# A change to a kernel

A Trainium2 kernel in Tile. Each change is traced through the code before it is run; then its result is given, and at the end why.

## The inputs

From the reference program:

~~~python
D_MODEL = 1024
BATCH = 1
SEQ = 1024
DEPTH = 1
N_MIXERS = 3
RMS_EPS = 1e-6
BLOCK = 128
NEG = -1e30
SWA_HEAD_DIM = 64
SWA_HEADS = D_MODEL // SWA_HEAD_DIM
SWA_KV_HEADS = SWA_HEADS // 8
SWA_GROUP = SWA_HEADS // SWA_KV_HEADS
WINDOW = 128
SB_HEAD_DIM = 64
SB_HEADS = D_MODEL // SB_HEAD_DIM
RET_QK_DIM = 256
RET_HEADS = D_MODEL // RET_QK_DIM
RET_V_DIM = 2 * RET_QK_DIM
D_FF = 4 * D_MODEL
N_A = len(range(0, DEPTH, N_MIXERS))
N_B = len(range(1, DEPTH, N_MIXERS))
N_C = len(range(2, DEPTH, N_MIXERS))
kernel_name = "hybrid_swa_stickbreak_retnet_trunk"
_drawn_inputs = setup_inputs
def setup_inputs(seed: int = 0) -> dict:
    key = jax.random.key(seed)
    ks = jax.random.split(key, 16)
    def dense(k, shape):
        return jax.random.normal(k, shape, jnp.float32) * (shape[-2] ** -0.5)
    def gain(k, shape):
        return 1.0 + 0.02 * jax.random.normal(k, shape, jnp.float32)
    swa_qkv_dim = (SWA_HEADS + 2 * SWA_KV_HEADS) * SWA_HEAD_DIM
    ret_in_dim = 2 * RET_HEADS * RET_QK_DIM + 2 * RET_HEADS * RET_V_DIM
    return {
        "x": jax.random.normal(ks[0], (BATCH, SEQ, D_MODEL), jnp.float32),
        "attn_norm": gain(ks[1], (DEPTH, D_MODEL)),
        "mlp_norm": gain(ks[2], (DEPTH, D_MODEL)),
        "final_norm": gain(ks[3], (D_MODEL,)),
        "swa_w_qkv": dense(ks[4], (N_A, D_MODEL, swa_qkv_dim)),
        "swa_sinks": 0.5 * jax.random.normal(ks[5], (N_A, SWA_HEADS), jnp.float32),
        "swa_w_o": dense(ks[6], (N_A, SWA_HEADS * SWA_HEAD_DIM, D_MODEL)),
        "sb_w_qkv": dense(ks[7], (N_B, D_MODEL, 3 * SB_HEADS * SB_HEAD_DIM)),
        "sb_w_o": dense(ks[8], (N_B, SB_HEADS * SB_HEAD_DIM, D_MODEL)),
        "ret_w_in": dense(ks[9], (N_C, D_MODEL, ret_in_dim)),
        "ret_w_o": dense(ks[10], (N_C, RET_HEADS * RET_V_DIM, D_MODEL)),
        "mlp_w_up": dense(ks[11], (DEPTH, D_MODEL, D_FF)),
        "mlp_w_down": dense(ks[12], (DEPTH, D_FF, D_MODEL)),
    }
def setup_inputs(seed=0):
    import zlib
    import numpy as np
    out = dict(_drawn_inputs(seed))
    spreads = {}
    factors = {'attn_norm': 5.903, 'mlp_norm': 8.462, 'final_norm': 26.979, 'swa_sinks': 82.082}
    for name, (base, spread) in spreads.items():
        noise = np.random.default_rng([zlib.crc32(name.encode()), seed]).standard_normal(out[name].shape)
        drawn = base * np.exp(spread * noise) if base else spread * noise
        out[name] = __import__('jax').numpy.asarray(drawn.astype(out[name].dtype))
    for name, factor in factors.items():
        out[name] = (out[name] * factor).astype(out[name].dtype)
    return out
~~~

## The kernel

This version passes the check below. Parts that the changes do not touch are left out, as marked.

~~~python
import numpy as np
import concourse.bass as bass
import concourse.tile as tile
from concourse import mybir
F32 = mybir.dt.float32
F32R = mybir.dt.float32r
I32 = mybir.dt.int32
AF = mybir.ActivationFunctionType
ALU = mybir.AluOpType
AX = mybir.AxisListType
PSUM = bass.MemoryType.PSUM
P = 128
T = 1024
DM = 1024
KT = DM // P
H = 16
HD = 64
NB = T // P
DFF = 4096
NG = DFF // (2 * P)
EPS = 1e-6
WARM = 9
Q0 = 4
RATE = 5.05
SCALE = HD ** -0.5
class Ordered:
    def __init__(self, tc, engine):
        self.tc, self.engine, self.ordered, self.prev = tc, engine, False, None
    def __getattr__(self, name):
        method = getattr(self.engine, name)
        def emit(*args, **kw):
            ins = method(*args, **kw)
            if self.ordered and self.prev is not None:
                self.tc.add_manual_dep(
                    ins.ins, self.prev,
                    mybir.DependencyInfo(mybir.DependencyClass.NoSync, mybir.DependencyReason.DATA), reason="order")
            self.prev = ins.ins.name if self.ordered else None
            return ins
        return emit
class Item:
    def __init__(self, first, second):
        self.steps = [first, second] if first else [second]
    def run(self):
        while self.steps:
            self.steps.pop(0)()
def trunk(tc, xT, gains, wqkv, wo, wup, wdn, bias_d, sinks_d, ident_d, mask_d, outT):
    nc = tc.nc
    v, s, g, pe = (Ordered(tc, e) for e in (nc.vector, nc.scalar, nc.gpsimd, nc.tensor))
    const = tc.alloc_tile_pool(name="const", bufs=1)
    big = tc.alloc_tile_pool(name="big", bufs=1)
    pmm = tc.alloc_tile_pool(name="pmm", bufs=2, space=PSUM)
    def atile(dt, name):
        return big.tile([P, 1024], dt, tag="A", name=name, bufs=16)
    def qtile(dt, name):
        return big.tile([P, 1024], dt, tag="Q", name=name, bufs=8)
    def otile(dt, name):
        return big.tile([P, 1024], dt, tag="O", name=name, bufs=6)
    def wtile(dt, name):
        return big.tile([P, 1024], dt, tag="W", name=name, bufs=6)
    def rtile(name):
        return big.tile([P, 1024], F32, tag="R", name=name, bufs=3)
    def mmtile(name):
        return pmm.tile([P, 512], F32, tag="mm", name=name)
    ident = const.tile([P, P], F32, name="ident")
    ones = const.tile([P, P], F32, name="ones")
    mask = const.tile([P, P], I32, name="mask")
    gn = const.tile([P, 3, KT], F32, name="gn")
    sinks = const.tile([P, KT, 4], F32, name="sinks")
    rq = const.tile([P, NB], F32, name="rq")
    eps = const.tile([P, 1], F32, name="eps")
    v.memset(ones, 1.0)
    v.memset(eps, EPS)
    def mm(out, lhsT, rhs, start, stop, **kw):
        pe.matmul(out, lhsT=lhsT, rhs=rhs, start=start, stop=stop, **kw)
    def tr(out, in_):
        pe.transpose(out, in_, ident)
    def wsplit(raw, hi, lo, sl):
        s.copy(hi[:, sl], raw[:, sl])
        v.tensor_tensor(lo[:, sl], raw[:, sl], hi[:, sl].bitcast(F32), op=ALU.subtract)
    def wload(src, alloc, name):
        raw = rtile(f"{name}_r")
        nc.sync.dma_start(raw, src)
        hi = alloc(F32R, f"{name}_h")
        lo = alloc(F32R, f"{name}_l")
        wsplit(raw, hi, lo, slice(0, 1024))
        return hi, lo
    def mm3(ps, w, x, sl, first, last):
        wh, wl = w
        xh, xl = x
        mm(ps, wh, xh[:, sl], first, False)
        mm(ps, wh, xl[:, sl], False, False)
        mm(ps, wl, xh[:, sl], False, last)
    def wsl(w, i):
        return w[0][:, i * P:(i + 1) * P], w[1][:, i * P:(i + 1) * P]
    def colsum(ps, sq, n, first, last):
        for b in range(n):
            mm(ps[:, b:b + 1], sq[:, b * P:(b + 1) * P], ones[:, 0:1], first and b == 0, last and b == n - 1,
               skip_group_check=True)
    def rstd(ps, n, name):
        st = const.tile([P, 4, NB], F32, tag="st", name=f"{name}_st", bufs=3)
        var, y0, b_, y = (st[:, i, 0:n] for i in range(4))
        s.activation(y, ps[:, 0:n], AF.Sqrt, bias=eps, scale=1.0 / DM)
        v.tensor_scalar(var, ps[:, 0:n], 1.0 / DM, EPS, op0=ALU.mult, op1=ALU.add)
        v.reciprocal(y0, y)
        v.tensor_tensor(b_, y0, y0, op=ALU.mult)
        v.scalar_tensor_tensor(b_, b_, -0.5, var, op0=ALU.mult, op1=ALU.mult)
        v.scalar_tensor_tensor(y, b_, 1.5, y0, op0=ALU.add, op1=ALU.mult)
        return y
    def diag(rn, b0, n, dg):
        v.tensor_tensor(dg[:, 0:n * P].rearrange("p (b c) -> p b c", b=n), ident.unsqueeze(1).to_broadcast([P, n, P]),
                        rn[:, b0:b0 + n].unsqueeze(2).to_broadcast([P, n, P]), op=ALU.mult)
    def bcast(n, ps, dg):
        mm(ps[:, 0:n * P], ones, dg[:, 0:n * P], True, True)
    att = tc.alloc_tile_pool(name="att", bufs=1)
    patt = tc.alloc_tile_pool(name="patt", bufs=1, space=PSUM)
    pe.ordered = True
    s.activation(rq, ones[:, 0:NB], AF.Square)
    warm = patt.tile([P, 512], F32, tag="pt", name="warm")
    for i in range(WARM):
        mm(warm[:, 0:P], ones, ones, True, True)
    def small(tag, name):
        return patt.tile([P, 512], F32, tag=tag, name=name)
    xg = []
    psk = patt.tile([P, 4, 256], F32, tag="S", name="psk", bufs=2)
    psv = patt.tile([P, 4, 256], F32, tag="S", name="psv", bufs=2)
# ... lines 126 to 128 left out
    HALVES = (slice(0, 512), slice(512, 1024))
    wkv = [(rtile(f"{n}_r"), wtile(F32R, f"{n}_h"), wtile(F32R, f"{n}_l")) for n in ("wk", "wv")]
    def kvpart(i, sl):
        raw, hi, lo = wkv[i]
        nc.sync.dma_start(raw[:, sl], wqkv[8 + i][:, sl])
        wsplit(raw, hi, lo, sl)
    xr = [qtile(F32, f"xr{k}") for k in range(KT)]
    sqs = {0: ssq}
    def squares(k):
        if k:
            sqs[k] = big.tile([P, 1024], F32, tag="PP", name=f"sq{k}", bufs=4)
        s.activation(sqs[k], xr[k], AF.Square)
        if 0 < k < 5:
            g.tensor_tensor(ssq, ssq, sqs[k], op=ALU.add)
        if k > 5:
            v.tensor_tensor(sqs[5], sqs[5], sqs[k], op=ALU.add)
        if k == KT - 1:
            v.tensor_tensor(ssq, ssq, sqs[5], op=ALU.add)
# ... lines 147 to 149 left out
        xh = atile(F32R, f"xh{k}")
        xl = atile(F32R, f"xl{k}")
        for sl in HALVES if k == 0 else (slice(0, 1024),):
# ... lines 153 to 159 left out
        for ka, sl in ((1, slice(256, 512)), (2, slice(512, 1024))):
# ... lines 161 to 175 left out
        for ps, w in ((psk, wkv[0]), (psv, wkv[1])):
# ... lines 177 to 181 left out
    qst, o_t, live, wts = {}, {}, {}, {}
# ... lines 183 to 185 left out
    jobs = [("q", m) for m in range(KT)] + [("o", mp) for mp in range(4)]
    def item(queue, first, second):
        it = Item(first, second)
        queue.append(it)
        return it
    def misc(n, any_=True):
        while later:
            it = later.pop(0)
            if it.steps:
                it.steps.pop(0)()
        while n and (evq or (any_ and prq)):
            it = (evq or prq).pop(0)
            if it.steps:
                it.steps.pop(0)()
                later.append(it)
                n -= 1
    def flush(items):
        for it in items:
            it.run()
    def prepare(j):
        if j >= len(jobs) or j in wts:
            return
        kind, m = jobs[j]
        raw = rtile(f"w{j}_r")
        nc.sync.dma_start(raw, wqkv[m] if kind == "q" else wo[0, m])
        hi, lo = wtile(F32R, f"w{j}_h"), wtile(F32R, f"w{j}_l")
        wts[j] = (hi, lo, [item(
            prq, lambda sl=sl: s.copy(hi[:, sl], raw[:, sl]),
            lambda sl=sl: v.tensor_tensor(lo[:, sl], raw[:, sl], hi[:, sl].bitcast(F32), op=ALU.subtract))
            for sl in HALVES])
# ... lines 216 to 249 left out
                    def hi_part(ps=ps, sl=sl, a=a, b=b):
                        s.copy(a[0:64, sl], ps[0:64])
                        s.copy(b[64:128, sl], ps[64:128])
                    def lo_part(ps=ps, sl=sl, a=a, b=b):
                        v.tensor_tensor(a[64:128, sl], ps[0:64], a[0:64, sl].bitcast(F32), op=ALU.subtract)
                        v.tensor_tensor(b[0:64, sl], ps[64:128], b[64:128, sl].bitcast(F32), op=ALU.subtract)
# ... lines 256 to 263 left out
    def fill(n):
        for _ in range(n):
            if next(filler, 0) == 0:
                return False
        return True
    def u_sinks(u):
        pr, b = divmod(u, 4)
        if b == 0:
            bias = att.tile([P, 2, P], F32, tag="bias", name=f"bias{pr}", bufs=2)
            nc.sync.dma_start(bias, bias_d[pr])
            live["bias", pr] = bias
        t = att.tile([P, 4, P + 1], F32, tag="t", name=f"t{u}", bufs=4)
        sm = att.tile([P, 3, 4], F32, tag="sm", name=f"sm{u}", bufs=4)
        live["t", u], live["sm", u] = t, sm
        g.tensor_copy(t[:, :, P:P + 1], sinks[:, pr].unsqueeze(2))
        if b == 0:
            g.memset(t[:, 0:2, 0:P], -1e30)
    def u_scores(u):
        pr, b = divmod(u, 4)
        kg = pr // 4
        S = patt.tile([P, 4, 256], F32, tag="S", name=f"S{u}", bufs=2)
# ... lines 285 to 295 left out
    def u_take(u):
        b = u % 4
        S, tm = live["S", u], live["t", u][:, :, 0:P]
        if b:
            s.copy(tm, S[:, :, 0:P])
            v.copy_predicated(tm, mask_b, S[:, :, P:2 * P])
        else:
            s.copy(tm[:, 2:4], S[:, 2:4, 0:P])
            v.copy_predicated(tm[:, 0:2], mask_b[:, 0:2], S[:, 0:2, 0:P])
            v.copy_predicated(tm[:, 2:4], mask_b[:, 2:4], S[:, 2:4, P:2 * P])
    def u_bias(u):
        pr, b = divmod(u, 4)
        tm = live["t", u][:, :, 0:P]
        for bl in range(2):
            n = 2 * b + bl
            v.scalar_tensor_tensor(tm[:, 2 * bl:2 * bl + 2], tm[:, 2 * bl:2 * bl + 2], rq[:, n:n + 1],
                                   live["bias", pr], op0=ALU.mult, op1=ALU.add)
    def u_max(u):
        v.tensor_reduce(live["sm", u][:, 0], live["t", u], axis=AX.X, op=ALU.max, negate=True)
    def u_exp(u, slots):
        t, sm = live["t", u], live["sm", u]
        for i in slots:
            s.activation(t[:, i], t[:, i], AF.Exp, bias=sm[:, 0, i:i + 1], accum_out=sm[:, 1, i:i + 1])
    def u_norm(u):
        tm, sm = live["t", u][:, :, 0:P], live["sm", u]
        v.reciprocal(sm[:, 2], sm[:, 1])
        g.tensor_tensor(tm, tm, sm[:, 2].unsqueeze(2).to_broadcast([P, 4, P]), op=ALU.mult)
    def u_transpose(u):
        t = live["t", u]
        pt = patt.tile([P, 512], F32, tag="pt", name=f"pt{u}")
        for i in range(4):
            tr(pt[:, i * P:(i + 1) * P], t[:, i, 0:P])
        live["pt", u] = pt
    def u_split(u):
        pt = live["pt", u]
        hl = att.tile([P, 2, 512], F32R, tag="hl", name=f"hl{u}", bufs=2)
        live["hl", u] = hl
        s.copy(hl[:, 0], pt)
        v.tensor_tensor(hl[:, 1], pt, hl[:, 0].bitcast(F32), op=ALU.subtract)
    def u_masks(u):
        hl = live["hl", u]
        cp = []
        for nm_, co, op_ in (("cur", 1, ALU.is_ge), ("prv", -1, ALU.is_gt)):
            m_ = big.tile([P, 1024], F32R, tag="PP", name=f"{nm_}{u}", bufs=4).rearrange("p (a c) -> p a c", a=2)
            g.affine_select(out=m_.rearrange("p a (h q) -> p (a h) q", h=4),
                            in_=hl.bitcast(F32).rearrange("p a (h q) -> p (a h) q", h=4),
                            pattern=[[0, 8], [co, P]], compare_op=op_, fill=0.0,
                            base=0, channel_multiplier=-co)
            cp.append(m_)
        live["cp", u] = cp
    def u_values(u):
# ... lines 347 to 349 left out
        pv = patt.tile([P, 2, 2, P], F32, tag="pv", name=f"pv{u}")
# ... lines 351 to 360 left out
    def u_low(u):
        pv = live["pv", u]
        c = att.tile([P, 256], F32, tag="c", name=f"c{u}", bufs=2).rearrange("p (a q) -> p a q", a=2)
        live["c", u] = c
        s.copy(c[0:64], pv[64:128, :, 0])
        s.copy(c[64:128], pv[0:64, :, 1])
    def u_sum(u):
        pv, c = live["pv", u], live["c", u]
        for hd in range(2):
            rows = slice(hd * 64, hd * 64 + 64)
            v.tensor_tensor(c[rows], pv[rows, :, hd], c[rows], op=ALU.add)
    def u_high(u):
        pr, b = divmod(u, 4)
        if b == 0:
            alloc = otile if pr < 3 else ktile if pr == 3 else wtile if pr == 4 else atile
            o_t[pr] = (alloc(F32R, f"oh{pr}"), alloc(F32R, f"ol{pr}"))
        s.copy(o_t[pr][0][:, b * 256:b * 256 + 256], live["c", u].rearrange("p a q -> p (a q)"))
    def u_rest(u):
        pr, b = divmod(u, 4)
        hi, lo = (x[:, b * 256:b * 256 + 256] for x in o_t[pr])
        v.tensor_tensor(lo, live["c", u].rearrange("p a q -> p (a q)"), hi.bitcast(F32), op=ALU.subtract)
    def ktile(dt, name):
        return big.tile([P, 1024], dt, tag="K", name=name, bufs=4)
    prepare(0)
    prepare(1)
    misc(4)
    dg1 = [otile(F32, f"dg1_{hf}") for hf in range(2)]
    for hf in range(2):
        diag(rn, hf * 4, 4, dg1[hf])
    v.tensor_scalar(rq, rn, SCALE, None, op0=ALU.mult)
    kf, vT = otile(F32, "kf"), otile(F32, "vT")
    s.copy(vT, psv)
    fill(Q0)
    for hf in range(2):
        ps = small(("pv", "pt")[hf], f"n1_{hf}")
        bcast(4, ps, dg1[hf])
        s.copy(rbc[:, HALVES[hf]], ps)
        v.tensor_tensor(kf[:, HALVES[hf]], psk[:, HALVES[hf]], rbc[:, HALVES[hf]], op=ALU.mult)
    def kprep(kg, queue):
        kh = big.tile([P, 1024], F32R, tag="K", name=f"kh{kg}", bufs=4)
        kl = big.tile([P, 1024], F32R, tag="K", name=f"kl{kg}", bufs=4)
        src = slice(kg * 64, kg * 64 + 64)
        oth = slice(64 - kg * 64, 128 - kg * 64)
        def one(sl):
            s.copy(kh[src, sl], kf[src, sl])
            s.copy(kh[oth, sl], kh[src, sl].bitcast(F32))
        def two(sl):
            v.tensor_tensor(kl[src, sl], kf[src, sl], kh[src, sl].bitcast(F32), op=ALU.subtract)
            v.tensor_copy(kl[oth, sl], kl[src, sl].bitcast(F32))
        KH.append(kh)
        KL.append(kl)
        return [item(queue, lambda sl=sl: one(sl), lambda sl=sl: two(sl)) for sl in HALVES]
    def vprep(n):
        ps = small(("pt", "pv")[n % 2], f"vt{n}")
        tr(ps[:, 0:P], vT[:, n * P:(n + 1) * P])
        vv = att.tile([P, 2, 2, 64], F32R, name=f"vv{n}")
        pv_ = ps[:, 0:P].rearrange("p (g d) -> p g d", g=2)
        s.activation(vv[:, :, 0], pv_, AF.Copy, scale=rn[:, n:n + 1])
        v.scalar_tensor_tensor(vv[:, :, 1], pv_, rn[:, n:n + 1], vv[:, :, 0].bitcast(F32),
                               op0=ALU.mult, op1=ALU.subtract)
        VV.append(vv)
    flush(kprep(0, []))
    fill(8 - Q0)
# ... lines 424 to 427 left out
    NU = 4 * KT
# ... lines 429 to 431 left out
    for e in (v, s, g):
        e.ordered = True
    due = 0.0
    for i in range(-2, NU + 2):
        n3 = [0, 0, 0]
        for x in range(3):
            due += RATE / 3
            n3[x] = int(due)
            due -= n3[x]
        on = lambda u: 0 <= u < NU
        if on(i + 2):
            u_scores(i + 2)
        if on(i - 2):
            u_sum(i - 2)
        if on(i + 1):
            u_exp(i + 1, (0, 1))
        misc(1, False)
        fill(n3[0])
        if on(i + 2):
# ... lines 451 to 469 left out
        fill(n3[1])
        misc(1 + (len(prq) > 2))
        if on(i - 1):
            u_values(i - 1)
            u_low(i - 1)
        misc(1, False)
        fill(n3[2])
        if on(i + 3) and i + 3 > 2:
            u_sinks(i + 3)
    while fill(1):
        misc(1)
    misc(100)
    for e in (v, s, g):
        e.ordered = False
    patt.release()
    att.release()
    mlp = tc.alloc_tile_pool(name="mlp", bufs=1)
    dram = tc.alloc_tile_pool(name="dram", bufs=1, space=bass.MemoryType.DRAM)
    pml = tc.alloc_tile_pool(name="pml", bufs=1, space=PSUM)
    BANKS = {"X": 3, "Z": 1, "Y": 2}
    def bank(tag, name):
        if tag == "mm":
            return mmtile(name)
        return pml.tile([P, 512], F32, tag=tag, name=name, bufs=BANKS[tag])
    def pptile(dt, name):
        return big.tile([P, 1024], dt, tag="PP", name=name, bufs=4)
    def two(tile_):
        return tile_.rearrange("p (a c) -> p a c", a=2)
    def temp(name):
        return mlp.tile([P, 2, 512], F32, tag="t4", name=name, bufs=6)
    def sqtile(name):
        return mlp.tile([P, 512], F32, tag="sq", name=name, bufs=4)
    def split1(src, alloc, name):
        t = two(alloc(F32R, name))
        s.copy(t[:, 0], src)
        v.tensor_tensor(t[:, 1], src, t[:, 0].bitcast(F32), op=ALU.subtract)
        return t[:, 0], t[:, 1]
    def split2(src, alloc, name):
        hi, lo = two(alloc(F32R, f"{name}_h")), two(alloc(F32R, f"{name}_l"))
        s.copy(hi, src)
        v.tensor_tensor(lo, src, hi.bitcast(F32), op=ALU.subtract)
        return [(hi[:, i], lo[:, i]) for i in range(2)]
    def mm3b(ps, w, x, c, first, last):
        (wh, wl), (xh, xl) = w, x
        c = slice(c * P, c * P + P)
        mm(ps, wh[:, c], xh, first, False, skip_group_check=True)
        mm(ps, wh[:, c], xl, False, False, skip_group_check=True)
        mm(ps, wl[:, c], xh, False, last, skip_group_check=True)
    hd = dram.tile([KT, P, T], F32, name="hd")
    hid = dram.tile([7, NG // 2, P, 2, 512], F32, name="hid")
    stat = {}
    def stat_sum(hf):
        ps = bank("Y", f"n2s{hf}")
        parts = stat.pop(("sq", hf))
        for i, sq in enumerate(parts):
            colsum(ps, sq, 4, i == 0, i == len(parts) - 1)
        rn2 = rstd(ps, 4, f"n2_{hf}")
        dg = sqtile(f"dg2_{hf}")
        diag(rn2, 0, 4, dg)
        stat["dg", hf] = dg
    def stat_bcast(hf):
        ps = bank("Y", f"n2b{hf}")
        bcast(4, ps, stat.pop(("dg", hf)))
        return ps
    def square(m, hf):
        sl = HALVES[hf]
        sq = sqtile(f"sq2_{m}_{hf}")
        s.activation(sq, h[m][:, sl], AF.Square)
        parts = stat.setdefault(("sq", hf), [])
        if m in (0, 6, 7):
            parts.append(sq)
        else:
            (g if m < 5 else v).tensor_tensor(parts[0], parts[0], sq, op=ALU.add)
    x1, XP = [], {}
    def norm_first(rb):
        for i in range(4):
            xt = temp(f"x1_{i}")
            for e in range(2):
                m = 2 * i + e
                v.scalar_tensor_tensor(xt[:, e], h[m][:, HALVES[0]], gn[:, 1, m:m + 1], rb, op0=ALU.mult, op1=ALU.mult)
            x1.append(xt)
            XP["b11", i], XP["b21", i] = split2(xt, qtile, f"xb{i}")
    def norm_second(rb):
        xtile = [lambda dt, n: atile(dt, n)] * 16 + [lambda dt, n: ktile(dt, n)] * 4
        def alloc(dt, name):
            return xtile.pop(0)(dt, name)
        tt = {}
        for i in range(4):
            xt, ta = temp(f"x2_{i}"), temp(f"ta{i}")
            for e in range(2):
                m = 2 * i + e
                v.scalar_tensor_tensor(xt[:, e], h[m][:, HALVES[1]], gn[:, 1, m:m + 1], rb, op0=ALU.mult, op1=ALU.mult)
                nc.sync.dma_start(hd[m], h[m])
            v.tensor_tensor(ta[:, 1], xt[:, 0], x1[i][:, 0], op=ALU.subtract)
            v.tensor_tensor(ta[:, 0], xt[:, 1], ta[:, 1], op=ALU.subtract)
            XP["t2", i], XP["t1", i] = split2(ta, alloc, f"xt{i}")
            XP["b22", i] = split1(xt[:, 1], alloc, f"xc{i}")
            g.tensor_tensor(x1[i][:, 0], ta[:, 0], x1[i][:, 0], op=ALU.subtract)
            g.tensor_tensor(x1[i][:, 1], x1[i][:, 1], ta[:, 0], op=ALU.subtract)
            tt[i] = x1[i]
            XP["t3", i], XP["t4", i] = split2(tt[i], alloc, f"xu{i}")
    def ring():
        tags, n = [wtile] * 6 + [otile] * 6, [0]
        def alloc(dt, name):
            n[0] += 1
            return tags[(n[0] - 1) % 12](dt, name)
        return alloc
    walloc = ring()
    WU = {}
    def up_first(p, alloc):
        raw = two(rtile(f"wu{p}a"))
        nc.sync.dma_start(raw, wup[p, 0])
        WU["a11", p], WU["a12", p] = split2(raw, alloc, f"wa{p}")
        return raw
    def up_rest(p, raw=None):
        if raw is None:
            raw = two(rtile(f"wu{p}c"))
            nc.sync.dma_start(raw, wup[p, 0])
        rw = two(rtile(f"wu{p}b"))
        nc.sync.dma_start(rw, wup[p, 1])
        sa, sb = temp(f"sa{p}"), temp(f"sb{p}")
        g.tensor_tensor(sb[:, 0], raw[:, 0], rw[:, 0], op=ALU.subtract)
        g.tensor_tensor(sa[:, 0], rw[:, 1], sb[:, 0], op=ALU.subtract)
        g.tensor_tensor(sa[:, 1], rw[:, 0], rw[:, 1], op=ALU.add)
        WU["s2", p], WU["s1", p] = split2(sa, walloc, f"ws{p}")
        g.tensor_tensor(sb[:, 1], raw[:, 1], sa[:, 0], op=ALU.subtract)
        WU["a22", p] = split1(rw[:, 1], walloc, f"wb{p}")
        WU["s3", p], WU["s4", p] = split2(sb, walloc, f"wt{p}")
    PS, OUT = {}, {}
    TERM = {1: ("a11", "b11"), 2: ("a12", "b21"), 3: ("s4", "b22"), 4: ("a22", "t4"),
            5: ("s1", "t1"), 6: ("s2", "t2"), 7: ("s3", "t3")}
    def relu2(out, a):
        v.scalar_tensor_tensor(out, a, 0.0, a, op0=ALU.max, op1=ALU.mult)
    def up_product(n, p):
        wn, xn = TERM[n]
        key = {1: "X", 6: "X", 7: "X", 4: "X", 2: "Z", 5: "Y", 3: "Y"}[n]
        first, last = n in (1, 2, 5), n in (4, 2, 3)
        if first:
            PS[key, p] = bank(key, f"u{key}{p}")
        ps = PS[key, p]
        for i in range(4):
            mm3b(ps, WU[wn, p], XP[xn, i], i, first and i == 0, last and i == 3)
        if n == 1:
            OUT["a", p] = two(pptile(F32, f"oa{p}"))
        elif n == 6:
            OUT["b", p] = temp(f"ob{p}")
        elif n == 7:
            OUT["d", p] = temp(f"od{p}")
        elif n == 4:
            OUT["c", p] = temp(f"oc{p}")
        c11, c22 = OUT["a", p][:, 0], OUT["a", p][:, 1]
        def store(i, ap):
            nc.sync.dma_start(hid[i - 1, p // 2][:, p % 2], ap)
        if n == 1:
            s.copy(c11, ps)
        elif n == 2:
            v.tensor_tensor(c11, ps, c11, op=ALU.add)
            relu2(c11, c11)
            store(2, c11)
        elif n == 6:
            s.copy(OUT["b", p][:, 0], ps)
        elif n == 7:
            d1 = OUT["d", p][:, 0]
            s.copy(c22, ps)
            v.tensor_tensor(c22, PS["Y", p], c22, op=ALU.add)
            relu2(c22, c22)
            store(5, c22)
            v.tensor_tensor(d1, c11, c22, op=ALU.add)
            store(1, d1)
        elif n == 4:
            c21, d4 = OUT["c", p][:, 0], OUT["c", p][:, 1]
            s.activation(c21, ps, AF.Relu)
            s.activation(c21, c21, AF.Square)
            v.tensor_tensor(d4, c21, c11, op=ALU.subtract)
            store(4, d4)
            g.tensor_tensor(c21, c21, c22, op=ALU.add)
            store(7, c21)
        elif n == 3:
            c12, d6 = OUT["b", p][:, 0], OUT["b", p][:, 1]
            v.tensor_tensor(c12, ps, c12, op=ALU.add)
            relu2(c12, c12)
            v.tensor_tensor(d6, c11, c12, op=ALU.add)
            store(6, d6)
            g.tensor_tensor(c12, c12, c22, op=ALU.subtract)
            store(3, c12)
    early = [lambda dt, n: otile(dt, n)] * 6
    def ealloc(dt, name):
        return early.pop(0)(dt, name)
    woa = [wtile] * 4 + [pptile] * 4
    def wo_load(mp):
        return wload(wo[1, mp], lambda dt, n: woa.pop(0)(dt, n), f"wo1_{mp}")
    ws = [wo_load(mp) for mp in range(4)]
    for p in range(3):
        up_first(p, ealloc)
    rb = None
    for hf in range(2):
        for m in range(KT):
            ps = mmtile(f"o1_{m}_{hf}")
            for kk in range(4):
                mm3(ps, wsl(ws[m // 2], (m % 2) * 4 + kk), o_t[4 + kk], HALVES[hf], kk == 0, kk == 3)
            v.tensor_tensor(h[m][:, HALVES[hf]], ps, h[m][:, HALVES[hf]], op=ALU.add)
            square(m, hf)
            if hf == 1 and m == 1:
                stat_sum(0)
            if hf == 1 and m == 3:
                norm_first(stat_bcast(0))
    up_product(1, 0)
    stat_sum(1)
    up_product(2, 0)
    up_product(1, 1)
    rb = stat_bcast(1)
    norm_second(rb)
    up_rest(0)
    up_product(2, 1)
    up_product(1, 2)
    up_product(2, 2)
    order = [(6, 0), (5, 0), (7, 0), (6, 1), (4, 0), (3, 0), (5, 1), (7, 1), (6, 2), (4, 1), (3, 1), (5, 2), (7, 2)]
    for p in range(2, NG):
        nxt = p + 1
        if p > 2:
            order += [(6, p), (5, p), (7, p)]
        order += ([(1, nxt)] if nxt < NG else []) + [(4, p)] + ([(2, nxt)] if nxt < NG else []) + [(3, p)]
    up_rest(1)
    for n, p in order:
        if n == 6 and p == 1:
            up_rest(2)
        if (n == 6 and p > 1):
            if p + 1 < NG:
                up_rest(p + 1, up_first(p + 1, walloc))
        up_product(n, p)
    A11, A12, A21, A22 = range(4)
    DOWN = {1: (A11, A22, ALU.add), 4: (A22, None, None), 5: (A11, A12, ALU.add), 7: (A12, A22, ALU.subtract),
            2: (A21, A22, ALU.add), 3: (A11, None, None), 6: (A21, A11, ALU.subtract)}
    INTO = {1: ((0, 0, 1), (1, 1, 1)), 4: ((0, 0, 1), (1, 0, 1)), 5: ((0, 0, -1), (0, 1, 1)), 7: ((0, 0, 1),),
            2: ((1, 0, 1), (1, 1, -1)), 3: ((0, 1, 1), (1, 1, 1)), 6: ((1, 1, 1),)}
    SEQ = (1, 4, 5, 7, 2, 3, 6)
    h = []
    for m in range(KT):
        hm = atile(F32, f"hr{m}")
        nc.sync.dma_start(hm, hd[m])
        h.append(hm)
    def operands(n, gg, alloc):
        a, b, op = DOWN[n]
        xr_ = two(ktile(F32, f"hr{n}_{gg}"))
        nc.sync.dma_start(xr_, hid[n - 1, gg])
        wr = two(rtile(f"wd{n}_{gg}"))
        nc.sync.dma_start(wr, wdn[a, gg])
        if op is not None:
            w2 = two(pptile(F32, f"we{n}_{gg}"))
            nc.sync.dma_start(w2, wdn[b, gg])
            wr_, wr = wr, temp(f"wf{n}_{gg}")
            g.tensor_tensor(wr[:, 0], wr_[:, 0], w2[:, 0], op=op)
            g.tensor_tensor(wr[:, 1], wr_[:, 1], w2[:, 1], op=op)
        return split2(wr, alloc, f"dw{n}_{gg}"), split2(xr_, alloc, f"dx{n}_{gg}")
    fin = {}
    def sumsq(key, parts, hf, cols, eng):
        for m in parts:
            if key not in fin:
                fin[key] = sqtile(f"ssq3{key}")[:, 0:cols.stop - cols.start]
                s.activation(fin[key], h[m][:, cols], AF.Square)
            else:
                sq = sqtile(f"sq3_{key}_{m}")[:, 0:cols.stop - cols.start]
                s.activation(sq, h[m][:, cols], AF.Square)
                eng.tensor_tensor(fin[key], fin[key], sq, op=ALU.add)
    def finish(t0, t1, sums, tags):
        sl, n = slice(t0, t1), t1 - t0
        nb = n // P
        ps_s = bank(tags[0], f"n3_{t0}")
        for i, sq in enumerate(sums):
            colsum(ps_s, sq, nb, i == 0, i == len(sums) - 1)
        rn3 = rstd(ps_s, nb, f"n3_{t0}")
        yield
        dg = sqtile(f"dg{t0}")
        end = t1 == T
        out = [temp(f"out{t0}_{i}") for i in range(4)]
        oms = [out[m // 2][:, m % 2, 0:n] for m in range(KT)]
        for m in range(KT):
            s.activation(oms[m], h[m][:, sl], AF.Copy, scale=gn[:, 2, m:m + 1])
        diag(rn3, 0, nb, dg)
        ps = bank(tags[1], f"n3b_{t0}")
        bcast(nb, ps, dg)
        if end:
            rb3 = ps[:, 0:n]
        else:
            rb3 = sqtile(f"rb{t0}")[:, 0:n]
            s.copy(rb3, ps[:, 0:n])
        yield
        for m in range(KT):
            (v if end else g).tensor_tensor(oms[m], oms[m], rb3, op=ALU.mult)
            if m % 2:
                nc.sync.dma_start(outT[:, m - 1:m + 1, sl], out[m // 2][:, :, 0:n])
    def evac(n, ps4, c0, c1):
        for mp, ps in enumerate(ps4):
            for mb, hf, sign in INTO[n]:
                m = 2 * mp + mb
                dst = h[m][:, hf * 512 + c0:hf * 512 + c1]
                if sign > 0:
                    v.tensor_tensor(dst, ps, dst, op=ALU.add)
                else:
                    v.tensor_tensor(dst, dst, ps, op=ALU.subtract)
    def step(ps4, w, x, g_, order_):
        for mp in order_:
            mm3b(ps4[mp], w, x, mp, g_ == 0, g_ == NG - 1)
    for k, n in enumerate(SEQ[:-1]):
        tags = ("X", "X", "X", "Z") if k % 2 == 0 else ("Y", "Y", "mm", "mm")
        ps4 = [bank(t, f"d{n}_{mp}") for mp, t in enumerate(tags)]
        for gg in range(NG // 2):
            wv_, xv_ = operands(n, gg, walloc)
            for e in range(2):
                step(ps4, wv_[e], xv_[e], 2 * gg + e, range(4))
        evac(n, ps4, 0, 512)
    sumsq("a", range(KT), 0, HALVES[0], g)
    sumsq("b", range(0, KT, 2), 1, HALVES[1], g)
    n = SEQ[-1]
    keep = []
    last_tags = [wtile] * 6 + [otile] * 6 + [qtile] * 8 + [atile] * 8 + [pptile, pptile, ktile, ktile]
    banks = [bank("X", f"d{n}_{i}") for i in range(3)] + [bank("Z", f"d{n}_3")]
    ps_q = [[banks[2 * q + mp // 2][:, (mp % 2) * 256:(mp % 2) * 256 + 256] for mp in range(4)] for q in range(2)]
    def lalloc(dt, name):
        return last_tags.pop(0)(dt, name)
    todo = [finish(0, 512, [fin["a"]], ("Y", "Y"))]
    def mmq(q, e_w, e_x, g_, mp):
        (wh, wl), (xh, xl) = e_w, e_x
        c, tq = slice(mp * P, mp * P + P), slice(q * 256, q * 256 + 256)
        first, last = g_ == 0 and mp % 2 == 0, g_ == NG - 1
        ps = ps_q[q][mp]
        mm(ps, wh[:, c], xh[:, tq], first, False, skip_group_check=True)
        mm(ps, wh[:, c], xl[:, tq], False, False, skip_group_check=True)
        mm(ps, wl[:, c], xh[:, tq], False, last, skip_group_check=True)
    for gg in range(NG // 2):
        wv_, xv_ = operands(n, gg, lalloc)
        for e in range(2):
            keep.append((wv_[e], xv_[e]))
            for mp in range(4):
                mmq(0, wv_[e], xv_[e], 2 * gg + e, mp)
        if gg in (2, 4, 6):
            next(todo[0], None)
    q0 = slice(512, 768)
    evac(n, ps_q[0], 0, 256)
    sumsq("c", (1, 3, 5, 7), 1, q0, v)
    todo = [finish(512, 768, [fin["b"][:, 0:256], fin["c"]], ("Y", "Y"))]
    sq7 = []
    for mp in (0, 1, 2, 3):
        for g_ in range(NG):
            w_, x_ = keep[g_]
            if mp % 2 == 0:
                mmq(1, w_, x_, g_, mp)
            else:
                (wh, wl), (xh, xl) = w_, x_
                c, tq = slice(mp * P, mp * P + P), slice(256, 512)
                ps = ps_q[1][mp]
                mm(ps, wh[:, c], xh[:, tq], False, False, skip_group_check=True)
                mm(ps, wh[:, c], xl[:, tq], False, False, skip_group_check=True)
                mm(ps, wl[:, c], xh[:, tq], False, g_ == NG - 1, skip_group_check=True)
        if mp < 3:
            next(todo[0], None)
        dst = h[2 * mp + 1][:, 768:1024]
        v.tensor_tensor(dst, ps_q[1][mp], dst, op=ALU.add)
        if mp < 3:
            sumsq("d", (2 * mp + 1,), 1, slice(768, 1024), v)
        else:
            sq = sqtile("sq3_last")[:, 0:256]
            s.activation(sq, dst, AF.Square)
    for _ in finish(768, 1024, [fin["b"][:, 256:512], fin["d"], sq], ("mm", "mm")):
        pass
    pml.release()
    dram.release()
    mlp.release()
    pmm.release()
    big.release()
    const.release()
def kernel(**inputs):
# ... lines 842 to 845 left out
    arrays = {
        "xT": x.T.reshape(KT, P, T).transpose(1, 0, 2),
        "gains": np.stack([a["attn_norm"][0], a["mlp_norm"][0], a["final_norm"]]).reshape(3, KT, P).transpose(2, 0, 1),
        "wqkv": a["swa_w_qkv"][0].reshape(KT, P, 10, P).transpose(2, 1, 0, 3).reshape(10, P, 1024),
        "wo": a["swa_w_o"][0].reshape(2, 4, P, 4, 2, P).transpose(0, 3, 2, 4, 1, 5).reshape(2, 4, P, 1024),
        "wup": a["mlp_w_up"][0].reshape(4, 2, P, NG, 2, P).transpose(3, 4, 2, 1, 0, 5).reshape(NG, 2, P, 2, 512),
        "wdn": a["mlp_w_down"][0].reshape(NG // 2, 2, 2, P, 4, 2, P).transpose(5, 2, 0, 3, 1, 4, 6).reshape(
            4, NG // 2, P, 2, 512),
        "sinks": np.broadcast_to(a["swa_sinks"][0].reshape(1, KT, 1, 2), (P, KT, 2, 2)).reshape(P, KT, 4),
    }
    idx = np.arange(P)
    dist = idx[:, None] - idx[None, :]
    dist = np.where(dist >= 0, dist, dist + P).astype(np.float32)
    slopes = np.exp2(np.float32(-8.0) * np.arange(1, H + 1, dtype=np.float32) / np.float32(H))
    bias = -slopes[:, None, None] * dist
    arrays["bias"] = bias.reshape(KT, 2, P, P).transpose(0, 2, 1, 3)
    arrays["ident"] = np.eye(P, dtype=np.float32)
    arrays["mask"] = (idx[None, :] <= idx[:, None]).astype(np.int32)
    arrays = {n: np.ascontiguousarray(x) for n, x in arrays.items()}
    nc = _bacc.Bacc("TRN2", target_bir_lowering=False, num_devices=1, dynamic_dma_scratch_size=1024)
    d = {n: nc.dram_tensor(n, x.shape, mybir.dt.from_np(x.dtype), kind="ExternalInput").ap() for n, x in arrays.items()}
    out = nc.dram_tensor("outT", (P, KT, T), F32, kind="ExternalOutput").ap()
# ... lines 868 to 870 left out
    r = _run(nc, [arrays], core_ids=[0])
    return np.ascontiguousarray(r.results[0]["outT"].transpose(2, 1, 0).reshape(1, T, DM))
~~~

## The check

Each version is built for the chip and then run in the instruction-level simulator with its race detector on. The run must end, and the outputs must be finite and agree with the reference within bounds. A version can fail by a data race, a semaphore race, a deadlock, NaN or inf, wrong values, a read of memory that it has not written, or a refusal by the build. The simulator fills memory that was never written with NaN and refuses most reads of bytes that still belong to an earlier tile. Tile gives a tile its slot at its first write; tiles of one tag take their slots in the order in which the code first writes them, while other ready work may be reordered; a deadlock over slots is found when the kernel is built.

## Change 1, to the kernel above

~~~diff
--- before.py
+++ after.py
@@ -515,8 +515,8 @@
         mm(ps, wh[:, c], xh, first, False, skip_group_check=True)
         mm(ps, wh[:, c], xl, False, False, skip_group_check=True)
         mm(ps, wl[:, c], xh, False, last, skip_group_check=True)
-    hd = dram.tile([KT, P, T], F32, name="hd")
-    hid = dram.tile([7, NG // 2, P, 2, 512], F32, name="hid")
+    hd = [dram.tile([P, T], F32, name=f"hd{m}") for m in range(KT)]
+    hid = [[dram.tile([P, 2, 512], F32, name=f"hid{i}_{gg}") for gg in range(NG // 2)] for i in range(7)]
     stat = {}
     def stat_sum(hf):
         ps = bank("Y", f"n2s{hf}")
@@ -541,33 +541,34 @@
         else:
             (g if m < 5 else v).tensor_tensor(parts[0], parts[0], sq, op=ALU.add)
     x1, XP = [], {}
-    def norm_first(rb):
-        for i in range(4):
-            xt = temp(f"x1_{i}")
-            for e in range(2):
-                m = 2 * i + e
-                v.scalar_tensor_tensor(xt[:, e], h[m][:, HALVES[0]], gn[:, 1, m:m + 1], rb, op0=ALU.mult, op1=ALU.mult)
-            x1.append(xt)
-            XP["b11", i], XP["b21", i] = split2(xt, qtile, f"xb{i}")
-    def norm_second(rb):
-        xtile = [lambda dt, n: atile(dt, n)] * 16 + [lambda dt, n: ktile(dt, n)] * 4
-        def alloc(dt, name):
-            return xtile.pop(0)(dt, name)
-        tt = {}
-        for i in range(4):
-            xt, ta = temp(f"x2_{i}"), temp(f"ta{i}")
-            for e in range(2):
-                m = 2 * i + e
-                v.scalar_tensor_tensor(xt[:, e], h[m][:, HALVES[1]], gn[:, 1, m:m + 1], rb, op0=ALU.mult, op1=ALU.mult)
-                nc.sync.dma_start(hd[m], h[m])
-            v.tensor_tensor(ta[:, 1], xt[:, 0], x1[i][:, 0], op=ALU.subtract)
-            v.tensor_tensor(ta[:, 0], xt[:, 1], ta[:, 1], op=ALU.subtract)
-            XP["t2", i], XP["t1", i] = split2(ta, alloc, f"xt{i}")
-            XP["b22", i] = split1(xt[:, 1], alloc, f"xc{i}")
-            g.tensor_tensor(x1[i][:, 0], ta[:, 0], x1[i][:, 0], op=ALU.subtract)
-            g.tensor_tensor(x1[i][:, 1], x1[i][:, 1], ta[:, 0], op=ALU.subtract)
-            tt[i] = x1[i]
-            XP["t3", i], XP["t4", i] = split2(tt[i], alloc, f"xu{i}")
+    def norm_first(i, rb):
+        xt = temp(f"x1_{i}")
+        for e in range(2):
+            m = 2 * i + e
+            v.scalar_tensor_tensor(xt[:, e], h[m][:, HALVES[0]], gn[:, 1, m:m + 1], rb, op0=ALU.mult, op1=ALU.mult)
+        x1.append(xt)
+        XP["b11", i], XP["b21", i] = split2(xt, qtile, f"xb{i}")
+    xslots = [atile] * 16 + [ktile] * 4
+    def xalloc(dt, name):
+        return xslots.pop(0)(dt, name)
+    def norm_second(i, rb):
+        xt, ta = temp(f"x2_{i}"), temp(f"ta{i}")
+        for e in range(2):
+            m = 2 * i + e
+            stt = v.scalar_tensor_tensor(xt[:, e], h[m][:, HALVES[1]], gn[:, 1, m:m + 1], rb,
+                                         op0=ALU.mult, op1=ALU.mult)
+        for m in (2 * i, 2 * i + 1):
+            d = nc.sync.dma_start(hd[m], h[m])
+            tc.add_manual_dep(d.ins, stt.ins.name, mybir.DependencyInfo(
+                mybir.DependencyClass.Sync, mybir.DependencyReason.DATA), reason="order")
+        v.tensor_tensor(ta[:, 1], xt[:, 0], x1[i][:, 0], op=ALU.subtract)
+        v.tensor_tensor(ta[:, 0], xt[:, 1], ta[:, 1], op=ALU.subtract)
+        XP["t2", i], XP["t1", i] = split2(ta, xalloc, f"xt{i}")
+        g.tensor_tensor(x1[i][:, 0], ta[:, 0], x1[i][:, 0], op=ALU.subtract)
+        g.tensor_tensor(x1[i][:, 1], x1[i][:, 1], ta[:, 0], op=ALU.subtract)
+        XP["b22", i] = split1(xt[:, 1], xalloc, f"xc{i}")
+    def norm_third(i):
+        XP["t3", i], XP["t4", i] = split2(x1[i], xalloc, f"xu{i}")
     def ring():
         tags, n = [wtile] * 6 + [otile] * 6, [0]
         def alloc(dt, name):
@@ -581,18 +582,22 @@
         nc.sync.dma_start(raw, wup[p, 0])
         WU["a11", p], WU["a12", p] = split2(raw, alloc, f"wa{p}")
         return raw
-    def up_rest(p, raw=None):
+    SUM = {}
+    def up_sums(p, raw, alloc):
         if raw is None:
             raw = two(rtile(f"wu{p}c"))
             nc.sync.dma_start(raw, wup[p, 0])
         rw = two(rtile(f"wu{p}b"))
         nc.sync.dma_start(rw, wup[p, 1])
-        sa, sb = temp(f"sa{p}"), temp(f"sb{p}")
+        sa, sb = alloc(f"sa{p}"), alloc(f"sb{p}")
         g.tensor_tensor(sb[:, 0], raw[:, 0], rw[:, 0], op=ALU.subtract)
         g.tensor_tensor(sa[:, 0], rw[:, 1], sb[:, 0], op=ALU.subtract)
         g.tensor_tensor(sa[:, 1], rw[:, 0], rw[:, 1], op=ALU.add)
+        g.tensor_tensor(sb[:, 1], raw[:, 1], sa[:, 0], op=ALU.subtract)
+        SUM[p] = rw, sa, sb
+    def up_splits(p):
+        rw, sa, sb = SUM.pop(p)
         WU["s2", p], WU["s1", p] = split2(sa, walloc, f"ws{p}")
-        g.tensor_tensor(sb[:, 1], raw[:, 1], sa[:, 0], op=ALU.subtract)
         WU["a22", p] = split1(rw[:, 1], walloc, f"wb{p}")
         WU["s3", p], WU["s4", p] = split2(sb, walloc, f"wt{p}")
     PS, OUT = {}, {}
@@ -619,7 +624,7 @@
             OUT["c", p] = temp(f"oc{p}")
         c11, c22 = OUT["a", p][:, 0], OUT["a", p][:, 1]
         def store(i, ap):
-            nc.sync.dma_start(hid[i - 1, p // 2][:, p % 2], ap)
+            nc.sync.dma_start(hid[i - 1][p // 2][:, p % 2], ap)
         if n == 1:
             s.copy(c11, ps)
         elif n == 2:
@@ -652,19 +657,21 @@
             store(6, d6)
             g.tensor_tensor(c12, c12, c22, op=ALU.subtract)
             store(3, c12)
-    early = [lambda dt, n: otile(dt, n)] * 6
     def ealloc(dt, name):
-        return early.pop(0)(dt, name)
+        return otile(dt, name)
     woa = [wtile] * 4 + [pptile] * 4
     def wo_load(mp):
         return wload(wo[1, mp], lambda dt, n: woa.pop(0)(dt, n), f"wo1_{mp}")
     ws = [wo_load(mp) for mp in range(4)]
     for p in range(3):
         up_first(p, ealloc)
+    for p in range(2):
+        up_sums(p, None, lambda name: two(ktile(F32, name)))
+    obanks = ["mm", "X", "mm", "X", "X"]
     rb = None
     for hf in range(2):
         for m in range(KT):
-            ps = mmtile(f"o1_{m}_{hf}")
+            ps = bank(obanks[(hf * KT + m) % 5], f"o1_{m}_{hf}")
             for kk in range(4):
                 mm3(ps, wsl(ws[m // 2], (m % 2) * 4 + kk), o_t[4 + kk], HALVES[hf], kk == 0, kk == 3)
             v.tensor_tensor(h[m][:, HALVES[hf]], ps, h[m][:, HALVES[hf]], op=ALU.add)
@@ -672,57 +679,67 @@
             if hf == 1 and m == 1:
                 stat_sum(0)
             if hf == 1 and m == 3:
-                norm_first(stat_bcast(0))
+                rb = stat_bcast(0)
+            if hf == 1 and m > 3:
+                norm_first(m - 4, rb)
+    EARLY = 5
     up_product(1, 0)
     stat_sum(1)
     up_product(2, 0)
+    up_splits(0)
     up_product(1, 1)
     rb = stat_bcast(1)
-    norm_second(rb)
-    up_rest(0)
+    for i in range(4):
+        norm_second(i, rb)
     up_product(2, 1)
     up_product(1, 2)
     up_product(2, 2)
-    order = [(6, 0), (5, 0), (7, 0), (6, 1), (4, 0), (3, 0), (5, 1), (7, 1), (6, 2), (4, 1), (3, 1), (5, 2), (7, 2)]
-    for p in range(2, NG):
+    for p in range(3, EARLY):
+        up_first(p, ealloc)
+        up_product(1, p)
+        up_product(2, p)
+    for i in range(4):
+        norm_third(i)
+    up_splits(1)
+    order = [(6, 0), (5, 0), (6, 1), (5, 1), (7, 0), (6, 2), (4, 0), (3, 0)]
+    for p in range(1, EARLY):
+        order += [(7, p)] + ([(5, p + 1)] if p + 1 < EARLY else [(1, EARLY)]) + [(4, p)]
+        order += [(3, p)] if p + 1 < EARLY else [(2, EARLY), (3, p)]
+        if p + 2 < EARLY:
+            order.insert(len(order) - 2, (6, p + 2))
+    for p in range(EARLY, NG):
         nxt = p + 1
-        if p > 2:
-            order += [(6, p), (5, p), (7, p)]
+        order += [(6, p), (5, p), (7, p)]
         order += ([(1, nxt)] if nxt < NG else []) + [(4, p)] + ([(2, nxt)] if nxt < NG else []) + [(3, p)]
-    up_rest(1)
+    ready = 2
     for n, p in order:
-        if n == 6 and p == 1:
-            up_rest(2)
-        if (n == 6 and p > 1):
-            if p + 1 < NG:
-                up_rest(p + 1, up_first(p + 1, walloc))
+        if n == 6 and p >= 1:
+            while ready <= min(p + 1, NG - 1):
+                raw = up_first(ready, walloc) if ready >= EARLY else None
+                up_sums(ready, raw, temp)
+                up_splits(ready)
+                ready += 1
         up_product(n, p)
     A11, A12, A21, A22 = range(4)
     DOWN = {1: (A11, A22, ALU.add), 4: (A22, None, None), 5: (A11, A12, ALU.add), 7: (A12, A22, ALU.subtract),
             2: (A21, A22, ALU.add), 3: (A11, None, None), 6: (A21, A11, ALU.subtract)}
     INTO = {1: ((0, 0, 1), (1, 1, 1)), 4: ((0, 0, 1), (1, 0, 1)), 5: ((0, 0, -1), (0, 1, 1)), 7: ((0, 0, 1),),
             2: ((1, 0, 1), (1, 1, -1)), 3: ((0, 1, 1), (1, 1, 1)), 6: ((1, 1, 1),)}
-    SEQ = (1, 4, 5, 7, 2, 3, 6)
-    h = []
-    for m in range(KT):
-        hm = atile(F32, f"hr{m}")
-        nc.sync.dma_start(hm, hd[m])
-        h.append(hm)
+    SEQ = (4, 1, 5, 7, 2, 3, 6)
     def operands(n, gg, alloc):
         a, b, op = DOWN[n]
-        xr_ = two(ktile(F32, f"hr{n}_{gg}"))
-        nc.sync.dma_start(xr_, hid[n - 1, gg])
+        xr_ = two((qtile if n == SEQ[0] else ktile)(F32, f"hr{n}_{gg}"))
+        nc.sync.dma_start(xr_, hid[n - 1][gg])
         wr = two(rtile(f"wd{n}_{gg}"))
         nc.sync.dma_start(wr, wdn[a, gg])
         if op is not None:
             w2 = two(pptile(F32, f"we{n}_{gg}"))
             nc.sync.dma_start(w2, wdn[b, gg])
             wr_, wr = wr, temp(f"wf{n}_{gg}")
-            g.tensor_tensor(wr[:, 0], wr_[:, 0], w2[:, 0], op=op)
-            g.tensor_tensor(wr[:, 1], wr_[:, 1], w2[:, 1], op=op)
+            v.tensor_tensor(wr, wr_, w2, op=op)
         return split2(wr, alloc, f"dw{n}_{gg}"), split2(xr_, alloc, f"dx{n}_{gg}")
     fin = {}
-    def sumsq(key, parts, hf, cols, eng):
+    def sumsq(key, parts, cols, eng):
         for m in parts:
             if key not in fin:
                 fin[key] = sqtile(f"ssq3{key}")[:, 0:cols.stop - cols.start]
@@ -738,26 +755,19 @@
         for i, sq in enumerate(sums):
             colsum(ps_s, sq, nb, i == 0, i == len(sums) - 1)
         rn3 = rstd(ps_s, nb, f"n3_{t0}")
+        dg = sqtile(f"dg{t0}")
+        diag(rn3, 0, nb, dg)
         yield
-        dg = sqtile(f"dg{t0}")
-        end = t1 == T
-        out = [temp(f"out{t0}_{i}") for i in range(4)]
-        oms = [out[m // 2][:, m % 2, 0:n] for m in range(KT)]
-        for m in range(KT):
-            s.activation(oms[m], h[m][:, sl], AF.Copy, scale=gn[:, 2, m:m + 1])
-        diag(rn3, 0, nb, dg)
         ps = bank(tags[1], f"n3b_{t0}")
         bcast(nb, ps, dg)
-        if end:
-            rb3 = ps[:, 0:n]
-        else:
-            rb3 = sqtile(f"rb{t0}")[:, 0:n]
-            s.copy(rb3, ps[:, 0:n])
-        yield
-        for m in range(KT):
-            (v if end else g).tensor_tensor(oms[m], oms[m], rb3, op=ALU.mult)
-            if m % 2:
-                nc.sync.dma_start(outT[:, m - 1:m + 1, sl], out[m // 2][:, :, 0:n])
+        for mp in range(4):
+            yield
+            out = temp(f"out{t0}_{mp}")
+            for e in range(2):
+                m = 2 * mp + e
+                v.scalar_tensor_tensor(out[:, e, 0:n], h[m][:, sl], gn[:, 2, m:m + 1], ps[:, 0:n],
+                                       op0=ALU.mult, op1=ALU.mult)
+            nc.sync.dma_start(outT[:, 2 * mp:2 * mp + 2, sl], out[:, :, 0:n])
     def evac(n, ps4, c0, c1):
         for mp, ps in enumerate(ps4):
             for mb, hf, sign in INTO[n]:
@@ -777,61 +787,62 @@
             wv_, xv_ = operands(n, gg, walloc)
             for e in range(2):
                 step(ps4, wv_[e], xv_[e], 2 * gg + e, range(4))
+            if k == 5:
+                sumsq("a", (gg,), HALVES[0], g)
+        if k == 0:
+            h = []
+            for m in range(KT):
+                hm = atile(F32, f"hr{m}")
+                nc.sync.dma_start(hm, hd[m])
+                h.append(hm)
         evac(n, ps4, 0, 512)
-    sumsq("a", range(KT), 0, HALVES[0], g)
-    sumsq("b", range(0, KT, 2), 1, HALVES[1], g)
     n = SEQ[-1]
     keep = []
-    last_tags = [wtile] * 6 + [otile] * 6 + [qtile] * 8 + [atile] * 8 + [pptile, pptile, ktile, ktile]
+    last_tags = [qtile] * 8 + [atile] * 8 + [wtile] * 6 + [otile] * 6 + [pptile, pptile, ktile, ktile]
     banks = [bank("X", f"d{n}_{i}") for i in range(3)] + [bank("Z", f"d{n}_3")]
     ps_q = [[banks[2 * q + mp // 2][:, (mp % 2) * 256:(mp % 2) * 256 + 256] for mp in range(4)] for q in range(2)]
     def lalloc(dt, name):
         return last_tags.pop(0)(dt, name)
-    todo = [finish(0, 512, [fin["a"]], ("Y", "Y"))]
-    def mmq(q, e_w, e_x, g_, mp):
-        (wh, wl), (xh, xl) = e_w, e_x
+    def mmq(q, g_, mp, first):
+        (wh, wl), (xh, xl) = keep[g_]
         c, tq = slice(mp * P, mp * P + P), slice(q * 256, q * 256 + 256)
-        first, last = g_ == 0 and mp % 2 == 0, g_ == NG - 1
         ps = ps_q[q][mp]
         mm(ps, wh[:, c], xh[:, tq], first, False, skip_group_check=True)
         mm(ps, wh[:, c], xl[:, tq], False, False, skip_group_check=True)
-        mm(ps, wl[:, c], xh[:, tq], False, last, skip_group_check=True)
+        mm(ps, wl[:, c], xh[:, tq], False, g_ == NG - 1, skip_group_check=True)
+    fa = None
     for gg in range(NG // 2):
         wv_, xv_ = operands(n, gg, lalloc)
         for e in range(2):
             keep.append((wv_[e], xv_[e]))
             for mp in range(4):
-                mmq(0, wv_[e], xv_[e], 2 * gg + e, mp)
-        if gg in (2, 4, 6):
-            next(todo[0], None)
-    q0 = slice(512, 768)
+                mmq(0, 2 * gg + e, mp, 2 * gg + e == 0 and mp % 2 == 0)
+        if gg < 4:
+            sumsq("b", (2 * gg,), HALVES[1], g)
+        if gg == 4:
+            fa = finish(0, 512, [fin["a"]], ("Y", "Y"))
+        if gg >= 4 and gg % 2 == 0:
+            next(fa)
     evac(n, ps_q[0], 0, 256)
-    sumsq("c", (1, 3, 5, 7), 1, q0, v)
-    todo = [finish(512, 768, [fin["b"][:, 0:256], fin["c"]], ("Y", "Y"))]
-    sq7 = []
-    for mp in (0, 1, 2, 3):
+    sumsq("c", (1, 3, 5, 7), slice(512, 768), v)
+    fb = finish(512, 768, [fin["b"][:, 0:256], fin["c"]], ("mm", "mm"))
+    for mp in range(4):
         for g_ in range(NG):
-            w_, x_ = keep[g_]
-            if mp % 2 == 0:
-                mmq(1, w_, x_, g_, mp)
-            else:
-                (wh, wl), (xh, xl) = w_, x_
-                c, tq = slice(mp * P, mp * P + P), slice(256, 512)
-                ps = ps_q[1][mp]
-                mm(ps, wh[:, c], xh[:, tq], False, False, skip_group_check=True)
-                mm(ps, wh[:, c], xl[:, tq], False, False, skip_group_check=True)
-                mm(ps, wl[:, c], xh[:, tq], False, g_ == NG - 1, skip_group_check=True)
-        if mp < 3:
-            next(todo[0], None)
+            mmq(1, g_, mp, g_ == 0 and mp % 2 == 0)
+            if g_ in (5, 11):
+                next(fa, None)
+            if mp > 0 and g_ in (3, 13):
+                next(fb, None)
         dst = h[2 * mp + 1][:, 768:1024]
         v.tensor_tensor(dst, ps_q[1][mp], dst, op=ALU.add)
         if mp < 3:
-            sumsq("d", (2 * mp + 1,), 1, slice(768, 1024), v)
+            sumsq("d", (2 * mp + 1,), slice(768, 1024), v)
         else:
             sq = sqtile("sq3_last")[:, 0:256]
             s.activation(sq, dst, AF.Square)
-    for _ in finish(768, 1024, [fin["b"][:, 256:512], fin["d"], sq], ("mm", "mm")):
-        pass
+    for f in (fa, fb, finish(768, 1024, [fin["b"][:, 256:512], fin["d"], sq], ("Y", "Y"))):
+        for _ in f:
+            pass
     pml.release()
     dram.release()
     mlp.release()
~~~

### Trace

1. Hunks in order.
- DRAM: `hd` becomes 8 tiles of [P, T] and `hid` becomes 7×8 tiles of [P, 2, 512].
- `norm_first` and `norm_second` work per `i`. `norm_third` takes over the `xu` splits. Slots are A×16 then K×4. The `hd` stores get a manual dependency on `stt`.
- `up_rest` is split into `up_sums` (tag R, temps through `alloc`) and `up_splits` (`walloc`).
- `store` indexes `hid[i - 1][p // 2]`. `ealloc` always gives tag O.
- Sums of p = 0, 1 go early into tag K. The `o1` tiles alternate over `mm` and `X`.
- `EARLY = 5`: new `up_first`, `up_product(1, p)` and `up_product(2, p)` for p = 3, 4, and a new `order`. `ready` drives the sums.
- Down phase: `SEQ` starts with 4. `h` is reloaded after k = 0. The first `hr` operands use tag Q. The weight combination moves to `v`.
- Tail: `sumsq` loses an argument, `finish` yields more often, `last_tags` is reordered, and `mmq` takes `first`. `finish` runs as `fa`, `fb` and a last one.

2. DRAM indices. `hid[n - 1][gg]` is a [P, 2, 512] tile. The store writes `[:, p % 2]` for p = 2gg and 2gg+1, so both halves are written before the read. `hd[m]` is written whole from `h[m]` and read whole. The names match, and Tile tracks each tile. Closed.

3. Tag A in the norms. Does moving the `xu` splits change who waits for whom? `norm_second` takes `xt` high, `xt` low and `xc`, so 3 per i and 12 A in four trips. `norm_third` takes 8: 4 more A (16 in all) and 4 K. By then every `h[m]` has had its last reads in `norm_second`. The lines that allocate `h` are left out, so its tag is not established here. The demand is no larger than the old 16 A + 4 K.

4. Tag K. `up_sums(0)` and `up_sums(1)` fill `sa0, sb0, sa1, sb1`, which is 4 of 4. `xu2` high and low can follow `up_splits(0)`. `xu3` needs `sa1` and `sb1` freed by `up_splits(1)`, which stands after `norm_third` in the code. Is that a cycle? `v` and `s` are unordered here (`e.ordered = False` for v, s, g), and `up_splits(1)` reads `SUM[1]` rather than any `xu`. It also takes its slots from W and O. No cycle closes within this pair alone.

5. Tag R. `rw0` and `rw1` stay held until their splits, leaving one slot of three for `wu3a` and `wu4a`. Each is freed by its own split2. That is enough.

6. `o1` tiles over `["mm", "X", "mm", "X", "X"]`. The 16 tiles are each read once by the add into `h` and then free. The groups are complete (`kk == 0` to `kk == 3`) and own whole banks. Nothing stays held for the product phase.

7. Tag O for the new early weights. `wa0`, `wa1` and `wa2` take two tiles each, so O is 6 of 6. `wa3` needs `wa0` free, and its last reader is `up_product(2, 0)`, earlier in the code. `wa4` needs `wa1`, whose last reader is (2, 1), also earlier. Good.

8. PSUM tag X across the products. Who holds an X bank, and for how long? The key map is `{1: "X", 6: "X", 7: "X", 4: "X", 2: "Z", 5: "Y", 3: "Y"}`, with `first` only for n in (1, 2, 5). So (1, p) opens a bank through `bank("X", ...)`. Products (6, p), (7, p) and (4, p) add into `PS["X", p]`, and the last readers are `s.activation(c21, ps, AF.Relu)` of n = 4 for that p. Each p therefore holds one X bank from (1, p) to (4, p). `BANKS` still says `"X": 3`.
Before the change the sequence was (1,0), (1,1), (1,2), then (4,0) and (4,1) before (1,3), so at most three were open.
After it:
- `up_product(1, 0)`: uX0, 1 of 3.
- `up_product(1, 1)`: uX1, 2 of 3.
- `up_product(1, 2)`: uX2, 3 of 3.
- loop p = 3: `up_product(1, 3)` asks for a fourth while uX0 to uX2 are all live.
- loop p = 4: `up_product(1, 4)` would be a fifth.

The first (4, p) is (4, 0), at index 6 of `order = [(6, 0), (5, 0), (6, 1), (5, 1), (7, 0), (6, 2), (4, 0), (3, 0)]`, traced after both loops.

9. Could the scheduler pull (6,0), (7,0) and (4,0) ahead of (1,3)? `pe.ordered = True` is set before the warm-up. The later reset covers only `for e in (v, s, g)`, so PE stays ordered. In `Ordered`, each PE instruction gets a dependency on the previous one. Hence (6,0), (7,0) and (4,0) depend on the first matmul of (1,3). That matmul needs an X slot, which comes free only when uX0's readers, including those of (4,0), are done. The cycle is (1,3) → slot of uX0 → (4,0) → (1,3). The Trainium skill, on the page "PSUM — Partial Sum Buffer", gives 8 banks per partition. Here X 3 + Z 1 + Y 2 + mm 2 = 8, so no spare bank exists, and a tag's `bufs` is fixed anyway.

10. Is there a second blockage of the same kind? `OUT["a", p] = two(pptile(...))` has 4 PP slots. `oa0` to `oa3` fill them, and `oa4` is a fifth. `c11` of `oa0` is last read around (4, 0) and (3, 0), and `c22` at (3, 0) too. So `s.copy(c11, ps)` of (1, 4) would wait on a tile released only by later PE products. This repeats the cycle on another resource. The first one, on X, is met earlier.

11. Remaining places, briefly.
- `norm_second` passes `mybir.DependencyClass.Sync`, a member seen only in this change. The direction (store after `stt`) is acyclic.
- `v.tensor_tensor(wr, wr_, w2, op=op)` reads two SBUF tiles at full 128 partitions, which is legal.
- `v.scalar_tensor_tensor` in `finish` has one PSUM tensor input. The skill's PSUM page allows a VectorE instruction at most one, so this is fine.
- `mmq` q = 1 uses `first` for even mp only. The odd mp shares the bank at disjoint columns and starts with cleared bits, which that page describes as overwriting.
- `sumsq("b", (2 * gg,), ...)` reads even m, and DOWN's last product 6 writes only `(1, 1, 1)`, the odd m. The even ones are final. Closed.

12. Weighing. The DRAM split, the norm slots, the K reuse and the tail show no fault in the printed lines. The X-tag cycle holds on every schedule, because the PE order chain and three live accumulating banks are both fixed. It would be found while slots are assigned during the build. The unfamiliar `Sync` member is only a small competing risk of a refusal. The forecast is a deadlock over PSUM slots at `up_product(1, 3)`.

Verdict before the run: it deadlocks (chance of passing: 3 in 100).

### Result

The version deadlocked.

~~~text
DeadlockException: Deadlock detected!
Tile uX3_3519 (needed by I-3520, InstMatmult from kernel.py::32) is waiting for a slot of tag 'X' of pool 'pml' (bufs=3); all of that tag's slots are held by uX0_3317, uX1_3381, uX2_3482.
Tile wb2_3655 (needed by I-3656, InstTensorCopy from kernel.py::32) is waiting for a slot of tag 'W' of pool 'big' (bufs=6); all of that tag's slots are held by wb0_3374, ws0_h_3370, ws0_l_3371, ws1_h_3603, wt0_h_3377, wt0_l_3378.
Tile wt1_h_3610 (needed by I-3612, InstTensorCopy from kernel.py::32) is waiting for a slot of tag 'O' of pool 'big' (bufs=6); all of that tag's slots are held by wa3_h_3515, wa3_l_3516, wa4_h_3552, wa4_l_3553, wb1_3607, ws1_l_3604.
Tile wu3b_3710 (needed by I-3711, InstDMACopy from kernel.py::591) is waiting for a slot of tag 'R' of pool 'big' (bufs=3); all of that tag's slots are held by wu2b_3643, wu2c_3641, wu3c_3708.
Tile xu3_l_3600 (needed by I-3602, InstTensorTensor from kernel.py::32) is waiting for a slot of tag 'K' of pool 'big' (bufs=4); all of that tag's slots are held by sb1_2994, xu2_h_3595, xu2_l_3596, xu3_h_3599.
Tile hr0_5913 (needed by I-5914, InstDMACopy from kernel.py::796) is waiting for a slot of tag 'A' of pool 'big' (bufs=16); all of that tag's slots are held by xc0_3412, xc1_3429, xc2_3446, xc3_3463, xt0_h_3406, xt0_l_3407, xt1_h_3423, xt1_l_3424, xt2_h_3440, xt2_l_3441, xt3_h_3457, xt3_l_3458, xu0_h_3587, xu0_l_3588, xu1_h_3591, xu1_l_3592.
If the tiles on a line above must be live at the same time, raise bufs= for their tag or give some of them another tag.
  line 879, in kernel: with tile.TileContext(nc) as tc:
~~~

## Trying a fix

Steps 8 and 9 found it: `uX3_3519` waits on tag X (`bufs=3`) behind uX0, uX1 and uX2, with `EARLY = 5`. The repair needs two more accumulator banks; the two `mm` banks stand unused from the last `o1` read until the down phase.

~~~diff
--- before.py
+++ after.py
@@ -611,5 +611,5 @@
         first, last = n in (1, 2, 5), n in (4, 2, 3)
         if first:
-            PS[key, p] = bank(key, f"u{key}{p}")
+            PS[key, p] = bank("mm" if key == "X" and 3 <= p < EARLY else key, f"u{key}{p}")
         ps = PS[key, p]
         for i in range(4):
~~~

Five open sums now fit: X holds p = 0 to 2, `mm` holds 3 and 4, and uX5 follows (4, 0). The W, O and K lines then unwind, since (2, 3) and (2, 4) free `wa3` and `wa4`. Step 10's PP wait remains, but it holds only the copy into `oa4`; (6, 4) needs that copy and stands after (3, 0). The main risk is a t4, W or O wait later in the reordered products. Chance of passing: 84 in 100.

The patched version passed the check.

The pass confirms that five open X sums fit over `X` and `mm`, and that no later slot wait closes a cycle; the patched version was not run on a chip. The patch cures the fault and gives up the two idle `mm` banks there, with `EARLY = 5` kept. "holds only the copy" is too narrow: the add of (2, 4) waits too. The W line unwinds for another reason than `wa3` and `wa4`, which are O tiles: `wb2` can take a slot of `ws0_h` or `ws0_l`, which come free after (5, 0), a product that the PE chain now reaches. `EARLY = 3`, which was not tried, would also keep the X tiles within three, at the cost of the early products of p = 3 and 4.

## Why change 1 failed

The rule comes from the slot allocator and the code's PE chain: a tile keeps its slot until its last use, and once the tag is full, a request in an ordered stream may not stand ahead of the instructions that the last uses of all the holders wait for; one holder that can be released is enough. Before the change, `order` put (4, 0) and (4, 1) ahead of (1, 3), so three banks were enough.

On a chip. The build stops while the instructions are being ordered, so no program exists and nothing reaches a chip.

The trace in hindsight. The forecast was right, and steps 8 and 9 decided it.

Step 10 is false in "This repeats the cycle on another resource". `oa4` is indeed a fifth PP tile, but what waits for it up to (3, 0) is the copy of (1, 4) and, behind it, the add, `relu2` and store of (2, 4). No PE product up to (3, 0) needs either, and `s` and `v` are unordered. The patched version keeps that wait and passes.

Step 9's "no spare bank exists" holds for the allotment, since all 8 are given to tags, but goes too far for this phase: both `mm` banks are idle, and the repair uses them.

The build reached slot assignment and the patched version passed, which settles the doubt about `DependencyClass.Sync`.

To carry over. When products are moved earlier in an ordered PE stream, count the accumulation tiles opened before the first one's last reader, per tag, against its `bufs`. For a further tag, check that some instruction that the holders' last uses depend on really waits on that tile before calling it a cycle; (6, 4) waits on `oa4`, but it stands after (3, 0).
